# A change to a kernel

A Trainium2 kernel in Tile. Each change is traced through the code before it is run; then its result is given, and at the end why.

## The inputs

From the reference program:

~~~python
D_MODEL = 1024
BATCH = 1
SEQ = 2048
DEPTH = 1
DEC_BATCH = 8
DEC_SEQ = 16
PAST_LEN = 1024
CHUNK = 64
MIX_WIDTH = D_MODEL
RET_WIDTH = MIX_WIDTH // 2
RET_HEADS = 4
RET_HEAD_DIM = RET_WIDTH // RET_HEADS
SSM_WIDTH = MIX_WIDTH - RET_WIDTH
SSM_GROUP = 16
SSM_GROUPS = SSM_WIDTH // SSM_GROUP
SSM_STATE = 64
IN_WIDTH = 4 * RET_WIDTH + 2 * SSM_WIDTH
ROPE_BASE = 10000.0
EPS = 1e-6
DT_MIN = 1e-3
DT_MAX = 1e-1
LAMBDA_RE_MAX = -1e-4
kernel_name = "retnet_s5_parallel_heads_stream_step"
_first_inputs = setup_inputs
_narrow_inputs = setup_inputs
~~~

The reference program's inputs, by name, type and shape:

~~~text
x_prompt: float32 [1, 2048, 1024]
x_sample: float32 [8, 16, 1024]
state_ret: float32 [1, 8, 4, 128, 128]
state_ssm_re: float32 [1, 8, 32, 64]
state_ssm_im: float32 [1, 8, 32, 64]
norm_g: float32 [1, 1024]
w_in: float32 [1, 1024, 3072]
ret_norm_g: float32 [1, 4, 128]
ssm_lambda_re: float32 [1, 32, 64]
ssm_lambda_im: float32 [1, 32, 64]
ssm_log_step: float32 [1, 32]
ssm_b_re: float32 [1, 32, 64, 16]
ssm_b_im: float32 [1, 32, 64, 16]
ssm_c_re: float32 [1, 32, 16, 64]
ssm_c_im: float32 [1, 32, 16, 64]
ssm_d: float32 [1, 512]
w_glu: float32 [1, 512, 512]
b_glu: float32 [1, 512]
w_out: float32 [1, 1024, 1024]
final_norm_g: float32 [1024]
~~~

## The kernel

This version passes the check below. Parts that the changes do not touch are left out, as marked.

~~~python
import math
from contextlib import ExitStack
import numpy as np
import concourse.bass as bass
import concourse.tile as tile
from concourse import mybir
from concourse._compat import with_exitstack
F32 = mybir.dt.float32
F32R = mybir.dt.float32r
BF16 = mybir.dt.bfloat16
F16 = mybir.dt.float16
I32 = mybir.dt.int32
AF = mybir.ActivationFunctionType
OP = mybir.AluOpType
PSUM = bass.MemoryType.PSUM
DRAM = bass.MemoryType.DRAM
D = 1024
NK = 8
NH = 4
EPS = 1e-6
NCOL = 281
CW = 128 * 2 + 24 + NCOL + 16
# ... lines 23 to 33 left out
        sc = 128.0 ** -0.5
# ... lines 35 to 46 left out
    inv = (10000.0 ** (-np.arange(half) / half)).astype(np.float32)
    pos = np.concatenate([np.arange(2048), np.tile(1024 + np.arange(16), 8)]).astype(np.float32)
    ang = (pos[:, None] * inv[None, :]).astype(np.float32).astype(np.float64)
    rot = np.concatenate([np.cos(ang), np.sin(ang)], axis=1)
    return np.eye(128, dtype=np.float32), c.astype(np.float32), rot.astype(np.float32)
@with_exitstack
def kernel_body(ctx: ExitStack, tc: tile.TileContext, eye, cst, rot, x_prompt, x_sample, state_ret,
# ... lines 54 to 57 left out
    dma = nc.sync.dma_start
    act = nc.scalar.activation
    V = nc.vector
    G = nc.gpsimd
    mm = nc.tensor.matmul
    tr = nc.tensor.transpose
    def dap(t, off, ap):
        return bass.AP(tensor=t.tensor, offset=t.offset + off, ap=ap)
    def pool(name, bufs=1, st=ctx, **kw):
        return st.enter_context(tc.tile_pool(name=name, bufs=bufs, **kw))
    def right(name, st):
        return pool(name, st=st, side="right", reuse_waits="tile")
    dr = pool("dr", space=DRAM)
    ps = pool("ps", space=PSUM)
    per = pool("per")
    ctx.enter_context(tc.manual_schedule())
    def pbank(tag, name):
        return ps.tile([128, 512], F32, tag=tag, name=name, bufs=2 if tag in ("pj", "aux") else 1)
    ud = dr.tile([512, 8, NCOL], F32, name="ud")
    gd = dr.tile([512, 8, NCOL], F32, name="gd")
    yd = dr.tile([512, 8, 280], F32, name="yd")
# ... lines 79 to 81 left out
    C = per.tile([128, CW], F32, name="C")
    ident = per.tile([128, 128], F32, name="ident")
# ... lines 84 to 93 left out
    V.memset(epsh, EPS / HS ** 2)
    gcol = per.tile([128, 20], F32, name="gcol")
    ones = per.tile([128, 128], F32, name="ones")
# ... lines 97 to 102 stand in the diff
    def orow(t):
        src = y_prompt if t < 16 else y_sample
        return dap(src, (t * 128 * D) if t < 16 else 0, [[D, 128], [1, D]])
    def rsqrt_col(out, ss, eb, tmp):
        G.tensor_tensor(tmp, ss, eb, OP.add)
        G.tensor_tensor(out, tmp, nhalf, OP.pow)
    class Hn:
# ... lines 110 to 116 stand in the diff
            self.s = s
            j = Sst.rearrange("p h a e -> p (h a e)").bitcast(BF16)
            act(j, self.x, AF.Square, scale=1.0 / (32.0 * HS), accum_out=s[:, 0:1])
            rsqrt_col(s[:, 2:3], s[:, 0:1], epsh, s[:, 1:2])
        def norm(self):
            V.tensor_scalar(self.x, self.x, self.s[:, 2:3], None, OP.mult)
        def half(self, q, bank="aux"):
            p = pbank(bank, "hnps")
# ... lines 125 to 143 stand in the diff
            o = self.raw
            if len(self.src.ap) == 3:
# ... lines 146 to 197 stand in the diff
    pt_ = pool("pt")
    EB = pt_.tile([128, 16, 2, 32], F32, name="EB")
    EA = pt_.tile([128, 16, 2, 9], F32, name="EA")
    h0 = pt_.tile([128, 2, 128], F32, name="h0")
# ... lines 202 to 212 stand in the diff
        def __init__(self):
            self.off, self.named = 0, {}
        def __call__(self, name, shape, bufs=1, share=None):
# ... lines 216 to 230 left out
                v = v.rearrange(f"p ({' '.join(ax)}) -> p {' '.join(ax)}", **{a: d for a, d in zip(ax, shape[1:])})
            return v
    sa = Carve()
# ... lines 234 to 240 stand in the diff
    def head_group(h_):
        return Group([dap(w_in, k * 128 * 3072 + h_ * 128, [[3072, 128], [512, 4], [1, 128]]) for k in range(NK)], h_)
    gu = ug_group(False)
    wu = gu.ws
    smalls = sa("smalls", [32, 4, 128], share="wt")
    Sst = tp.tile([128, 2, 2, 128], F32, name="Sst", bufs=1)
# ... lines 247 to 251 left out
    hns[1].load()
    for k in range(4, NK):
        wu[k].load()
# ... lines 255 to 263 stand in the diff
    def warm_up(n):
        for _ in range(n):
            mm(pw[:, 0:128], warm, warm, start=True, stop=True)
    warm_up(13)
# ... lines 268 to 285 stand in the diff
            for blk in range(2):
# ... lines 287 to 293 stand in the diff
        for i in range(3):
            tr(pt[:, i * 16:(i + 1) * 16], L3[:, i, :], ident[:16, :16])
        Z = sa("Z", [128, 12, 16])
# ... lines 297 to 317 left out
        WS = sa("WS", [128, 6, 192], share="ws")
        def exp_(out, x, n):
            M = 12582912.0 + 127.0
            t0, t1, t2, t3 = (WS[:, i, 0:n] for i in range(4))
# ... lines 322 to 340 left out
        TH = sa("TH", [128, 12, 16])
# ... lines 342 to 350 left out
        CS = sa("CS", [128, 2, 12, 16])
        M0 = 12582912.0
        th = TH.rearrange("p a b -> p (a b)")
        cs, sn = (CS[:, i].rearrange("p a b -> p (a b)") for i in range(2))
        t0, t1, t2, t3, kf, m = (WS[:, i, :] for i in range(6))
        cq, sq = kf, m
# ... lines 357 to 372 left out
        V.scalar_tensor_tensor(t1, t1, 1.0, th, op0=OP.add, op1=OP.mult)
# ... lines 374 to 388 left out
        t0, t1, t2 = z(), z(), z()
# ... lines 390 to 443 left out
        for b4 in range(8):
# ... lines 445 to 489 left out
            src = ka[:, 112:240]
# ... lines 491 to 501 left out
        for E, nmax, i0 in ((EB, 32, 3), (EA, 8, 8)):
# ... lines 503 to 505 left out
            while n <= nmax:
# ... lines 507 to 509 left out
                if 1 < n < nmax:
                    sh = [128, 16, n - 1]
                    ub = [CS[:, r, i, :, None].to_broadcast(sh) for r in range(2)]
# ... lines 513 to 518 stand in the diff
    hns[0].stat()
    gu.square(0)
    hns[0].norm()
# ... lines 522 to 529 left out
    gu.square(4)
    gu.square(5, True)
    hns[1].norm()
# ... lines 533 to 539 stand in the diff
    def rest_smalls():
        p = pbank("st", "smps")
        tr(p[:, 0:4], smalls[0:4, 1, :], ident[:4, :4])
# ... lines 543 to 547 left out
    DT = sa("DT", [64, 8])
    pend_store = []
# ... lines 550 to 571 stand in the diff
        elif cb % 2:
            ev = lambda o_, i_: act(o_, i_, AF.Copy, scale=grp.inv)
        else:
# ... lines 575 to 593 stand in the diff
        mm(ov, w[:, 0, c], hl, start=False, stop=False)
        mm(ov, w[:, 1, c], hh, start=False, stop=k == NK - 1)
    class Step:
        def __init__(self, h_, t, grp):
            self.h, self.t, self.grp, self.ws = h_, t, grp, grp.ws
# ... lines 599 to 605 stand in the diff
            mm(self.pj, hl, w[:, 0, :], start=False, stop=k == NK - 1)
        def r0(self):
            h_, t = self.h, self.t
            pj = self.pj
            ct = rots[:, t, 0:64]
            st_ = rots[:, t, 64:128]
            inv, vs = self.grp.inv, self.grp.vs
            A = tp.tile([128, 2, 2, 64], F32, tag="A", name="A", bufs=1)
            Pm = tp.tile([128, 2, 2, 64], F32, tag="Pm", name="Pm", bufs=1)
# ... lines 615 to 621 stand in the diff
            i = 0 if t < 16 else 1
            act(self.vt, pj[:, 256:384], AF.Copy, scale=vs[:, i:i + 1])
            if t == 16:
# ... lines 625 to 631 stand in the diff
            for q in range(2):
                tr(p[:, q * 128:(q + 1) * 128], self.rot[:, q].rearrange("p a d -> p (a d)"), ident)
            self.qkT = tp.tile([128, 2, 128], F32, name="qkT", bufs=2)
            act(self.qkT, p[:, 0:256].rearrange("p (q n) -> p q n", q=2), AF.Copy)
        def r2(self):
# ... lines 637 to 642 left out
        def stats(self, o):
            h_ = self.h
            s = tp.tile([128, 4], F32, name="ss", bufs=2)
# ... lines 646 to 648 left out
            self.on = tp.tile([128, 128], F32, name="on", bufs=1)
            V.scalar_tensor_tensor(self.on, o, s[:, 2:3], self.gg, op0=OP.mult, op1=OP.mult)
        def r3(self):
            h_, t = self.h, self.t
# ... lines 653 to 668 left out
            self.Sb = tp.tile([128, 8, 128], F32, tag="Sb", name="Sb", bufs=1)
            dma(self.Sb, dap(state_ret, self.h * 16384, [[128, 128], [65536, 8], [1, 128]]))
        def r3s(self):
            h_ = self.h
            Sb = self.Sb
# ... lines 674 to 680 left out
        def state(self, q):
            Sb = self.Sb
            kr = self.rot[:, 1].rearrange("p a d -> p (a d)")
            pst = pbank("st", "sst")[:, 0:256]
            mm(pst, kr[32 * q:32 * q + 32, :], self.v2[32 * q:32 * q + 32].rearrange("p a e -> p (a e)"),
               start=True, stop=True)
            sv = Sb[:, 2 * q:2 * q + 2, :]
            V.scalar_tensor_tensor(sv, sv, float(GAM[self.h] ** 16), pst.rearrange("p (b e) -> p b e", b=2),
                                   op0=OP.mult, op1=OP.add)
            if q == 3:
                dma(dap(rs_sample, self.h * 16384, [[128, 128], [65536, 8], [1, 128]]), Sb)
        def r3s2(self):
            po = pbank("tr", "ots")
            tr(po[:, 0:128], self.oT, ident)
            self.stats(po[:, 0:128])
        def r4(self):
# ... lines 697 to 703 stand in the diff
    stream, hooks = [], {}
    def hook(i, f):
        hooks.setdefault(max(int(i), 0), []).append(f)
    groups = []
    def add_group(grp, first, last):
        groups.append((grp, first, last))
    def add_ug(gate, grp):
        ws = grp.ws
        first = len(stream)
        for ci, (ts, _) in enumerate(chunks):
            t0, nt = ts[0], len(ts)
            if ci == 0 and not gate:
                banks = {}
                def slot(k, t0=t0, nt=nt, banks=banks):
                    if k == 0:
                        for cb, q in enumerate(("pj", "pj", "sc", "o")):
                            banks[cb] = pbank(q, "ups")
                    for cb in range(4):
                        ug_mm(banks[cb], ws[k].t, k, cb, t0, nt)
                for k in range(NK):
                    stream.append(lambda k=k, slot=slot: slot(k))
                for cb in range(4):
                    hook(len(stream) - 1, lambda cb=cb, ci=ci, banks=banks: evac(ci, cb, grp, gate, banks[cb]))
                hook(len(stream) + 3, flush_store)
                continue
            for cb in range(4):
                cur = {}
                def slot(k, cb=cb, t0=t0, nt=nt, cur=cur):
                    if k == 0:
                        cur[0] = pbank("pj", "ups")
                    ug_mm(cur[0], ws[k].t, k, cb, t0, nt)
# ... lines 735 to 741 stand in the diff
        grp = head_group(h_)
        first = len(stream)
        for t in tiles:
            st_ = Step(h_, t, grp)
            st_.at = len(stream)
            seq.append(st_)
            for k in range(NK):
# ... lines 749 to 759 stand in the diff
    PER = 34
# ... lines 761 to 780 stand in the diff
        hook(i + 4, hn.norm)
        hook(i + lat, lambda: hn.half(0))
# ... lines 783 to 785 left out
    for t, i, j in ((2, 0, 4), (3, 2, 6)):
        hook(i, hns[t].stat)
        hook(i + 1, hns[t].norm)
# ... lines 789 to 797 stand in the diff
        hook(64 + 14 * i, lambda t=t, n=n: dma(rots[:, t:t + n, :], dap(rot, t * 16384, [[128, 128], [16384, n], [1, 128]])))
    sp = [None]
    def s5(name, shape, dt=F32, bufs=1):
        return sp[0].tile(shape, dt, tag=name, name=name, bufs=bufs)
    class S5:
        def __init__(self, g):
            self.g = g
# ... lines 805 to 847 left out
        def tables(self, i):
# ... lines 849 to 852 left out
            E = self.E
# ... lines 854 to 884 left out
        def rot1(self, i):
            E = self.E
# ... lines 887 to 916 left out
        def y(self):
            self.py = [pbank("aux", "yps") for e in range(2)]
            for e in range(2):
                o = self.py[e][:, 0:280]
                for i, (a, b) in enumerate(((0, 0), (0, 1), (1, 0))):
                    mm(o, self.wc[:, a, e, :], self.U[:, b, e, 1:NCOL], start=i == 0, stop=False)
# ... lines 923 to 934 stand in the diff
            act(self.gw, self.gw, AF.Tanh, scale=0.7978845608028654)
        def gelu4(self):
# ... lines 937 to 945 left out
        for f, at in ((q.split_v, (-7, -5)), (q.split_u, (-6, -4)), (q.tables, (-2, 0, 2, 4, 6)), (q.rot1, (7, 8, 10, 12)),
                      (q.rot2, (14, 17)), (q.scan, (18, 20)), (q.unrot, (21, 23)), (q.states, (26, 27, 29, 31)),
                      (q.split_c, (28, 32)), (q.split_h, (33, 36))):
# ... lines 949 to 958 left out
    S5END = C1 + PER * 15 + 60
    def ssm_states():
# ... lines 961 to 968 left out
        for r, (dp, ds) in enumerate(((hre_prompt, hre_sample), (him_prompt, him_sample))):
            for e in range(2):
# ... lines 971 to 1026 stand in the diff
                self.p = pbank("aux" if cb % 2 else "pj", "glps")[:, 0:280]
# ... lines 1028 to 1057 stand in the diff
            hook(n, lambda t=t, cb=cb: glus[t].tanh(cb))
            hook(n + (10, 9, 7, 5, 4, 3, 1, 0)[t], lambda t=t, cb=cb: glus[t].gate(cb))
    class Out:
# ... lines 1061 to 1074 stand in the diff
                self.split_o()
# ... lines 1076 to 1106 stand in the diff
            V.tensor_tensor(s[:, 3:4], s[:, 0:1], s[:, 1:2], OP.add)
            rsqrt_col(s[:, 5:6], s[:, 3:4], epsc, s[:, 4:5])
            for c in (slice(0, 512), slice(512, 1024)):
                V.scalar_tensor_tensor(self.r[:, c], self.x[:, c], s[:, 5:6], fg[:, c], op0=OP.mult, op1=OP.mult)
# ... lines 1111 to 1132 left out
    for t in range(8):
        for k in range(NK):
            def slot(t=t, k=k):
                glus[t].mmul(k)
# ... lines 1137 to 1161 stand in the diff
        if t + 1 < 17:
            outs[t + 1].split()
# ... lines 1164 to 1180 left out
def kernel(**inputs):
# ... lines 1182 to 1187 left out
    eye, cst, rot = host_constants()
    arrays, args = {}, []
    for name, a in [("eye", eye), ("cst", cst), ("rot", rot)] + [(n, inputs[n]) for n in _INS]:
        a = _np.ascontiguousarray(a)
        arrays[f"in_{name}_dram"] = a
        args.append(nc.dram_tensor(f"in_{name}_dram", a.shape, _mybir.dt.from_np(a.dtype), kind="ExternalInput").ap())
    for i, shape in enumerate(_OUTS):
        args.append(nc.dram_tensor(f"out_{i}_dram", shape, _mybir.dt.float32, kind="ExternalOutput").ap())
# ... lines 1196 to 1199 left out
~~~

## The check

Each version is built for the chip and then run in the instruction-level simulator with its race detector on. The run must end, and the outputs must be finite and agree with the reference within bounds. A version can fail by a data race, a semaphore race, a deadlock, NaN or inf, wrong values, a read of memory that it has not written, or a refusal by the build. The simulator fills memory that was never written with NaN and refuses most reads of bytes that still belong to an earlier tile. Tile gives a tile its slot at its first write; tiles of one tag take their slots in the order in which the code first writes them, while other ready work may be reordered; a deadlock over slots is found when the kernel is built.

## Change 1, to the kernel above

~~~diff
--- before.py
+++ after.py
@@ -97,6 +97,10 @@
     V.memset(ones, 1.0)
     ngT, rgT, bgT = gcol[:, 0:8], gcol[:, 8:12], gcol[:, 12:16]
     ng2 = per.tile([128, 8], F32, name="ng2")
+    ex = per.tile([128, 64], F32, name="ex")
+    EX, egc, hwg = ex[:, 0:8].bitcast(I32), ex[:, 8:9].bitcast(I32), ex[:, 9:10].bitcast(I32)
+    alc, alz, syc, tsc, icc = ex[:, 16:20], ex[:, 20:21], ex[:, 21:22], ex[:, 22:23], ex[:, 23:24]
+    YS = per.tile([128, 16], F32, name="YS")
     def xrow(t):
         src = x_prompt if t < 16 else x_sample
         return dap(src, (t * 128 * D) if t < 16 else 0, [[D, 128], [1, D]])
@@ -110,7 +114,7 @@
         def __init__(self, t):
             self.t = t
         def load(self):
-            self.x = R1[:, self.t].rearrange("p k l n -> p (k l n)").bitcast(F32)
+            self.x = R(self.t).rearrange("p k l n -> p (k l n)").bitcast(F32)
             dma(self.x, xrow(self.t))
         def stat(self):
             s = xp.tile([128, 4], F32, tag="xs", name="xs", bufs=3)
@@ -125,19 +129,20 @@
             for j in range(4):
                 k = 4 * q + j
                 tr(p[:, j * 128:(j + 1) * 128], self.x[:, k * 128:(k + 1) * 128], ident)
-            hh = R1[:, self.t, 4 * q:4 * q + 4, 0, :]
+            rt = R(self.t)
+            hh = rt[:, 4 * q:4 * q + 4, 0, :]
             pv = p.rearrange("p (k n) -> p k n", k=4)
             act(hh, pv, AF.Copy)
-            V.tensor_tensor(R1[:, self.t, 4 * q:4 * q + 4, 1, :], pv, hh, OP.subtract)
+            V.tensor_tensor(rt[:, 4 * q:4 * q + 4, 1, :], pv, hh, OP.subtract)
     wr = pool("wr", bufs=3)
     nraw = [0]
     def rawtile():
         nraw[0] += 1
         i = (nraw[0] - 1) % 8
-        pl = wr if i < 3 or wr2[0] is None else wr2[0]
+        pl = wr if i < 3 else wr2
         return pl.tile([128, 512], F32, tag="raw", name="raw")
     class Ws:
-        def __init__(self, src, dst, scale=None, group=None):
+        def __init__(self, src, dst, scale, group):
             self.src, self.dst, self.scale, self.group = src, dst, scale, group
         def load(self):
             self.raw = rawtile()
@@ -146,52 +151,65 @@
                 o = o.rearrange("p (a b) -> p a b", b=128)
             dma(o, self.src)
         def split(self):
-            d = self.dst() if callable(self.dst) else self.dst
-            self.t = d
-            hi = d[:, 0, :] if self.group else d[:, 0, :].bitcast(F32)
-            sc = self.group.gs[:, self.scale:self.scale + 1] if self.group else self.scale
-            if sc is not None:
-                act(d[:, 0, :], self.raw, AF.Copy, scale=sc)
-                V.scalar_tensor_tensor(d[:, 1, :], self.raw, sc, hi, op0=OP.mult, op1=OP.subtract)
-            else:
-                act(d[:, 0, :], self.raw, AF.Copy)
-                V.tensor_tensor(d[:, 1, :], self.raw, hi, OP.subtract)
+            d = self.t = self.dst()
+            sc = self.group.gs[:, self.scale:self.scale + 1]
+            act(d[:, 0, :], self.raw, AF.Copy, scale=sc)
+            V.scalar_tensor_tensor(d[:, 1, :], self.raw, sc, d[:, 0, :], op0=OP.mult, op1=OP.subtract)
+    def square(raw, a, vec):
+        j = wr.tile([128, 512], BF16, tag="wv" if vec else "wj", name="wj", bufs=1)
+        if vec:
+            V.scalar_tensor_tensor(j, raw, 1.0, raw, op0=OP.mult, op1=OP.mult, accum_out=a)
+        else:
+            act(j, raw, AF.Square, accum_out=a)
     class Group:
-        def __init__(self, srcs, h_=None):
-            self.ws = [Ws(src, wtile, k, self) for k, src in enumerate(srcs)]
+        def __init__(self, srcs, h_=None, dst=None, norm=True):
+            self.n, self.norm = len(srcs), norm
+            self.ws = [Ws(src, dst(k) if dst else wtile, k if norm else 0, self) for k, src in enumerate(srcs)]
             self.h = h_
             self.gs = None
         def square(self, k, vec=False):
             if self.gs is None:
                 self.c = per.tile([128, 32], F32, tag="gc", name="gc", bufs=2)
                 self.gs, self.ss = self.c[:, 0:8], self.c[:, 8:16]
-            raw, a = self.ws[k].raw, self.ss[:, k:k + 1]
-            j = wr.tile([128, 512], BF16, tag="wv" if vec else "wj", name="wj", bufs=1)
-            if vec:
-                V.scalar_tensor_tensor(j, raw, 1.0, raw, op0=OP.mult, op1=OP.mult, accum_out=a)
-            else:
-                act(j, raw, AF.Square, accum_out=a)
-        def scale(self, bank="aux"):
+            square(self.ws[k].raw, self.ss[:, k:k + 1], vec)
+        def pre(self):
+            if self.norm:
+                V.tensor_tensor(self.ss, self.ss, ng2, OP.mult)
+        def mat(self, bank="sc"):
+            self.p = pbank(bank, "nps")
+            mm(self.p[:, 0:self.n], ones, self.ss[:, 0:self.n], start=True, stop=True)
+        def fin(self):
             c = self.c
-            p = pbank(bank, "nps")
-            V.tensor_tensor(c[:, 24:32], self.ss, ng2, OP.mult)
-            mm(p[:, 0:8], ones, c[:, 24:32], start=True, stop=True)
             n2, hb, eb = c[:, 16:17], c[:, 17:18].bitcast(I32), c[:, 18:20].bitcast(I32)
-            V.tensor_reduce(n2, p[:, 0:8], mybir.AxisListType.X, OP.add)
+            V.tensor_reduce(n2, self.p[:, 0:self.n], mybir.AxisListType.X, OP.add)
             V.tensor_scalar(hb, n2.bitcast(I32), 24, None, OP.logical_shift_right)
             V.tensor_scalar(eb[:, 0:1], hb, -1.0, 204.0, OP.mult, OP.add)
             V.tensor_scalar(eb[:, 1:2], hb, 50.0 - math.log2(HS), None, OP.add)
             V.tensor_scalar(c[:, 20:22].bitcast(I32), eb, 23, None, OP.logical_shift_left)
             self.inv = c[:, 21:22]
-            V.tensor_scalar(self.gs, ngT, c[:, 20:21], None, OP.mult)
-            if self.h is not None:
-                self.vs = per.tile([128, 4], F32, tag="hv", name="hv", bufs=2)
-                V.tensor_scalar(self.vs, C[:, 256 + self.h:272 + self.h:4], self.inv, None, OP.mult)
+            if self.norm:
+                V.tensor_scalar(self.gs, ngT, c[:, 20:21], None, OP.mult)
+            else:
+                V.tensor_copy(self.gs[:, 0:1], c[:, 20:21])
+                V.tensor_copy(hwg, hb)
+                return
+            if self.h is None:
+                V.tensor_copy(egc, eb[:, 0:1])
+                return
+            h_ = self.h
+            self.vs = per.tile([128, 4], F32, tag="hv", name="hv", bufs=2)
+            V.tensor_scalar(self.vs, C[:, 256 + h_:272 + h_:4], self.inv, None, OP.mult)
+            V.tensor_scalar(EX[:, h_:h_ + 1], eb[:, 0:1], -8.0, None, OP.add)
+            V.tensor_scalar(alc[:, h_:h_ + 1].bitcast(I32), EX[:, h_:h_ + 1], 23, None, OP.logical_shift_left)
+        def scale(self, bank="sc"):
+            self.pre()
+            self.mat(bank)
+            self.fin()
     def pump(gen, n=1):
         for _ in range(n):
             if next(gen, None) is None:
                 return
-    stR, stT = (ctx.enter_context(ExitStack()) for _ in range(2))
+    stR = ExitStack()
     wr = pool("wr", bufs=3)
     xp = pool("xp")
     ubp = pool("ubp")
@@ -202,11 +220,14 @@
     R8 = pt_.tile([128, 16], F32, name="R8")
     finp = pt_.tile([128, 2, 16], F32, name="finp")
     fins = pt_.tile([128, 2, 8, 16], F32, name="fins")
-    R1 = right("hn", stR).tile([128, 17, NK, 2, 128], F16, name="R1")
-    ring = pool("ring", bufs=16, st=stR, side="right")
-    rots = right("rots", stT).tile([128, 17, 128], F32, name="rots")
-    tp = right("tp", stT)
-    wr2 = [pool("wr2", bufs=5, st=stT, side="right")]
+    R1a = right("hna", ctx).tile([128, 9, NK, 2, 128], F16, name="R1a")
+    ring = pool("ring", bufs=16, side="right")
+    rots = right("rots", ctx).tile([128, 17, 128], F32, name="rots")
+    tp = right("tp", ctx)
+    wr2 = pool("wr2", bufs=5, side="right")
+    R1b = right("hnb", stR).tile([128, 8, NK, 2, 128], F16, name="R1b")
+    def R(t):
+        return R1a[:, t] if t < 9 else R1b[:, t - 9]
     stP = ctx.enter_context(ExitStack())
     zf = pool("setup", st=stP).tile([128, 8112], F32, name="zf")
     class Carve:
@@ -234,7 +255,7 @@
     for nm, n_ in (("ct", 576), ("wt", 512), ("tw", 576), ("ws", 1152), ("cw", 1024), ("Bm2", 1024)):
         sa(nm, [128, n_])
     wtile = lambda: ring.tile([128, 2, 512], F16, tag="w", name="w")
-    chunks = [((0, 1), 0), ((2, 3), 33), ((4, 5, 6, 7), 65), ((8, 9, 10), 129), ((11, 12, 13), 177), ((14, 15, 16), 225)]
+    chunks = [((0, 1), 0), ((2, 3), 33), ((4, 5), 65), ((6, 7, 8), 97), ((9, 10, 11, 12), 145), ((13, 14, 15, 16), 209)]
     hns = {t: Hn(t) for t in range(17)}
     def ug_group(gate):
         return Group([dap(w_in, k * 128 * 3072 + (2560 if gate else 2048), [[3072, 128], [1, 512]]) for k in range(NK)])
@@ -255,9 +276,8 @@
     dma(smalls[0:4, 1, :], dap(ret_norm_g, 0, [[128, 4], [1, 128]]))
     dma(smalls[0:4, 2, :], dap(b_glu, 0, [[128, 4], [1, 128]]))
     dma(smalls[0:8, 3, 0:64], dap(ssm_d, 0, [[64, 8], [1, 64]]))
-    for t in range(2, 17):
+    for t in range(2, 9):
         hns[t].load()
-    dma(C, cst)
     warm = sa("ct", [128, 576])[:, 0:128]
     V.memset(warm, 0.0)
     pw = pbank("pj", "warm")
@@ -268,18 +288,17 @@
     def idle(n):
         for _ in range(n):
             yield 1
-    def s5_setup():
-        n16 = [128, 16]
-        L3 = sa("L3", [16, 3, 128])
-        ls = sa("ls", [16, 2])
-        hst = sa("hst", [128, 2, 128], share="ct")
+    L3 = sa("L3", [16, 3, 128])
+    ls = sa("ls", [16, 2])
+    hst = sa("hst", [128, 2, 128], share="ct")
+    Bm = sa("Bm", [128, 2, 16, 16], share="Bm2")
+    cn = sa("cn", [128, 2, 2, 128], share="tw")
+    def s5_loads():
         dma(L3[:, 0, :], dap(lam_re, 0, [[128, 16], [1, 128]]))
         dma(L3[:, 1, :], dap(lam_im, 0, [[128, 16], [1, 128]]))
         dma(ls, dap(log_step, 0, [[2, 16], [1, 2]]))
         dma(hst[:, 0, :], dap(state_ssm_re, 0, [[128, 128], [1, 128]]))
         dma(hst[:, 1, :], dap(state_ssm_im, 0, [[128, 128], [1, 128]]))
-        Bm = sa("Bm", [128, 2, 16, 16], share="Bm2")
-        cn = sa("cn", [128, 2, 2, 128], share="tw")
         for r, src in ((0, b_re), (1, b_im)):
             dma(Bm[:, r], dap(src, 0, [[16, 128], [2048, 16], [1, 16]]))
         for r, src in ((0, c_re), (1, c_im)):
@@ -287,7 +306,8 @@
                 for e in range(2):
                     dma(cn[:, r, blk, e * 64:(e + 1) * 64],
                         dap(src, blk * 8 * 2048 + e * 1024, [[2048, 8], [64, 16], [1, 64]]))
-        yield from idle(4)
+    def s5_setup():
+        n16 = [128, 16]
         V.tensor_copy(L3[:, 2, :].rearrange("g (e p) -> g e p", e=2), ls[:, :, None].to_broadcast([16, 2, 64]))
         yield from idle(3)
         pt = pbank("sc", "lamps")
@@ -513,6 +533,10 @@
                     yield from cmul(E[:, :, 0, n + 1:2 * n], E[:, :, 1, n + 1:2 * n], E[:, :, 0, 1:n], E[:, :, 1, 1:n], ub[0], ub[1], sh)
                 yield 1
                 n, i = 2 * n, i + 1
+    s5_loads()
+    for t in range(9, 17):
+        hns[t].load()
+    dma(C, cst)
     setup = s5_setup()
     p = pbank("st", "smps")
     tr(p[:, 0:8], smalls[0:8, 0, :], ident[:8, :8])
@@ -533,7 +557,7 @@
     gu.square(6)
     gu.square(7, True)
     hns[1].half(0, "aux")
-    gu.scale("sc")
+    gu.scale()
     hns[1].half(1, "tr")
     wu[0].split()
     wu[1].split()
@@ -550,22 +574,23 @@
     def flush_store(keep=0):
         while len(pend_store) > keep:
             pend_store.pop(0)()
-    nub, xh = [0], [None]
-    def ubuf(gate):
-        i = nub[0] % 8
-        if gate or i < 4:
-            nub[0] += 1
-            return ubp.tile([128, 560], F32, tag="ub", name="ub", bufs=4)[:, 0:512]
-        if i % 2 == 0:
+    xh = [None]
+    def ubuf(ci, cb, gate):
+        if gate or ci % 2:
+            return ubp.tile([128, 576], F32, tag="ub", name="ub", bufs=4)
+        if cb % 2 == 0:
             xh[0] = xp.tile([128, D], F32, tag="x", name="xu", bufs=2)
-        nub[0] += 1
-        return xh[0][:, 512 * (i % 2):512 * (i % 2) + 512]
+        return xh[0][:, 512 * (cb % 2):512 * (cb % 2) + 512]
     def evac(ci, cb, grp, gate, pj):
         ts, i0 = chunks[ci]
         nt = len(ts)
+        npr, o = nt * 16, 0
         W = nt * 16 + (1 if i0 == 0 else 0)
-        npr, o = nt * 16, 0
-        ub = ubuf(gate).rearrange("p (s j) -> p s j", s=8)
+        if 16 in ts:
+            npr, W = 48, 72
+        elif i0 == 0:
+            o = 1
+        ub = ubuf(ci, cb, gate)[:, 0:W * 8].rearrange("p (s j) -> p s j", s=8)
         dst = gd if gate else ud
         if gate:
             ev = lambda o_, i_: act(o_, i_, AF.Silu, scale=grp.inv)
@@ -575,19 +600,18 @@
             ev = lambda o_, i_: V.tensor_scalar(o_, i_, grp.inv, None, OP.mult)
         if i0 == 0:
             V.memset(ub[:, :, 0:1], 0.0)
-            o = 1
         if 16 in ts:
-            npr, W = 32, 56
-            V.memset(ub[:, :, 32:56].rearrange("p s (b h) -> p s b h", h=3)[:, :, :, 0:1], 0.0)
+            V.memset(ub[:, :, 48:72].rearrange("p s (b h) -> p s b h", h=3)[:, :, :, 0:1], 0.0)
         ev(ub[:, :, o:o + npr].rearrange("p s j -> p j s"), pj[:, :npr * 8].rearrange("p (j s) -> p j s", s=8))
         if 16 in ts:
             for hf in range(2):
-                ev(ub[:, :, 33 + hf:33 + hf + 22:3].rearrange("p s b -> p b s"),
-                   pj[:, 256:384].rearrange("p (b h s) -> p b h s", h=2, s=8)[:, :, hf, :])
-        pend_store.append(lambda: dma(dap(dst, cb * 128 * 8 * NCOL + i0, [[8 * NCOL, 128], [NCOL, 8], [1, W]]), ub[:, :, 0:W]))
+                ev(ub[:, :, 49 + hf:49 + hf + 22:3].rearrange("p s b -> p b s"),
+                   pj[:, 384:512].rearrange("p (b h s) -> p b h s", h=2, s=8)[:, :, hf, :])
+        pend_store.append(lambda: dma(dap(dst, cb * 128 * 8 * NCOL + i0, [[8 * NCOL, 128], [NCOL, 8], [1, W]]), ub))
     def ug_mm(o, w, k, cb, t0, nt):
-        hh = R1[:, t0:t0 + nt, k, 0, :]
-        hl = R1[:, t0:t0 + nt, k, 1, :]
+        rr, q = (R1a, t0) if t0 < 9 else (R1b, t0 - 9)
+        hh = rr[:, q:q + nt, k, 0, :]
+        hl = rr[:, q:q + nt, k, 1, :]
         c = slice(cb * 128, (cb + 1) * 128)
         ov = o[:, :nt * 128].rearrange("p (t n) -> p t n", t=nt)
         mm(ov, w[:, 0, c], hh, start=k == 0, stop=False)
@@ -599,7 +623,8 @@
         def proj(self, k):
             if k == 0:
                 self.pj = pbank("pj", "pj")
-            hh, hl = R1[:, self.t, k, 0, :], R1[:, self.t, k, 1, :]
+            rt = R(self.t)
+            hh, hl = rt[:, k, 0, :], rt[:, k, 1, :]
             w = self.ws[k].t
             mm(self.pj, hh, w[:, 0, :], start=k == 0, stop=False)
             mm(self.pj, hh, w[:, 1, :], start=False, stop=False)
@@ -615,7 +640,7 @@
             for o, c in ((Pm, st_), (A, ct)):
                 V.scalar_tensor_tensor(o.rearrange("p q a d -> p (q a) d"), pj[:, 0:256].rearrange("p (q d) -> p q d", q=4),
                                        inv, c[:, None, :].to_broadcast([128, 4, 64]), op0=OP.mult, op1=OP.mult)
-            self.rot = tp.tile([128, 2, 2, 64], F32, name="rot", bufs=2)
+            self.rot = tp.tile([128, 2, 2, 64], F32, name="rot", bufs=3)
             for a in range(2):
                 G.tensor_tensor(self.rot[:, :, a, :], A[:, :, a, :], Pm[:, :, 1 - a, :], OP.add if a else OP.subtract)
             self.vt = tp.tile([128, 128], F32, name="vt", bufs=2)
@@ -625,7 +650,7 @@
                 self.v2 = tp.tile([128, 2, 128], F32, name="v2", bufs=1)
                 act(self.v2[:, 0, :], pj[:, 256:384], AF.Copy, scale=vs[:, 2:3])
                 act(self.v2[:, 1, :], pj[:, 256:384], AF.Copy, scale=vs[:, 3:4])
-            self.gg = tp.tile([128, 128], F32, name="gg", bufs=2)
+            self.gg = tp.tile([128, 128], F32, name="gg", bufs=3)
             act(self.gg, pj[:, 384:512], AF.Silu, scale=inv)
         def r1(self):
             p = pbank("tr", "qkps")
@@ -697,7 +722,7 @@
             p = pbank("tr", "onps")
             tr(p[:, 0:128], self.on, ident)
             onT = tp.tile([128, 128], F32, name="onT", bufs=2)
-            act(onT, p[:, 0:128], AF.Copy, scale=rgT[:, self.h:self.h + 1])
+            act(onT, p[:, 0:128], AF.Copy, scale=alc[:, self.h:self.h + 1])
             self.onT = onT
         def st(self):
             dma(dap(od, self.t * 65536 + self.h * 128, [[512, 128], [1, 128]]), self.onT)
@@ -735,7 +760,7 @@
                 for k in range(NK):
                     stream.append(lambda k=k, slot=slot: slot(k))
                 hook(len(stream) - 1, lambda cb=cb, ci=ci, cur=cur: evac(ci, cb, grp, gate, cur[0]))
-                hook(len(stream) + (-1 if gate and ci == 5 else 4), flush_store)
+                hook(len(stream) + 4, flush_store)
         add_group(grp, first, len(stream) - NK)
     seq = []
     def add_head(h_, tiles):
@@ -749,11 +774,11 @@
                 stream.append(lambda k=k, st_=st_: st_.proj(k))
         add_group(grp, first, len(stream) - NK)
     add_ug(False, gu)
-    order = [0, 1, 2, 3, 4, 5, 6, 7, 16] + list(range(8, 16))
-    for h_ in range(NH):
+    order = list(range(9)) + [16] + list(range(9, 16))
+    add_head(0, order)
+    add_ug(True, ug_group(True))
+    for h_ in range(1, NH):
         add_head(h_, order)
-    D0 = len(stream)
-    add_ug(True, ug_group(True))
     G0 = len(stream)
     SP0 = 290
     C1 = SP0 + 14
@@ -761,20 +786,20 @@
     for s in seq:
         n = s.at
         hook(n + 7, s.r0)
-        hook(n + 13, s.r1)
-        hook(n + 15, s.r2)
+        hook(n + 15, s.r1)
+        hook(n + 17, s.r2)
         if s.t < 16:
-            hook(n + 21, s.r3)
-            hook(n + 26, s.r4)
-            hook(n + 30, s.st)
+            hook(n + 23, s.r3)
+            hook(n + 28, s.r4)
+            hook(n + 32, s.st)
         else:
             hook(n, s.r3s_load)
-            hook(n + 17, s.r3s)
-            hook(n + 23, s.r3s2)
+            hook(n + 19, s.r3s)
+            hook(n + 25, s.r3s2)
             for q in range(4):
-                hook(n + 18 + 2 * q, lambda s=s, q=q: s.state(q))
-            hook(n + 28, s.r4)
-            hook(n + 31, s.st)
+                hook(n + 20 + 2 * q, lambda s=s, q=q: s.state(q))
+            hook(n + 30, s.r4)
+            hook(n + 33, s.st)
     def prep(t, i, lat, gap=2):
         hn = hns[t]
         hook(i, hn.stat)
@@ -789,9 +814,8 @@
         hook(j, lambda t=t: hns[t].half(0))
         hook(j, lambda t=t: hns[t].half(1))
     hook(9, rest_smalls)
-    for t, i, lat in ((4, 8, 10), (5, 13, 11), (6, 18, 11), (7, 23, 11),
-                      (8, 42, 9), (9, 48, 9), (10, 54, 9), (11, 74, 10), (12, 80, 10), (13, 86, 10),
-                      (14, 106, 10), (15, 112, 10), (16, 118, 10)):
+    for t, i, lat in ((4, 7, 10), (5, 12, 14), (6, 24, 22), (7, 32, 20), (8, 40, 20),
+                      (9, 50, 18), (10, 58, 18), (11, 66, 18), (12, 76, 16), (13, 86, 20), (14, 96, 18), (15, 104, 18), (16, 112, 16)):
         prep(t, i, lat)
     for i in range(5):
         t, n = 4 * i, 1 if i == 4 else 4
@@ -923,12 +947,12 @@
                 for i, (a, b) in enumerate(((0, 0), (0, 1), (1, 0))):
                     mm(o, self.wc[:, a, 2 + e, :], self.hl[:, b, e, 0:280], start=False, stop=i == 2)
         def out(self):
-            self.ys = ubp.tile([128, 560], F32, tag="ub", name="ysb", bufs=4).rearrange("p (e n) -> p e n", e=2)
+            self.ys = ubp.tile([128, 576], F32, tag="ub", name="ysb", bufs=4)[:, 0:560].rearrange("p (e n) -> p e n", e=2)
             for e in range(2):
                 act(self.ys[:, e, :], self.py[e][:, 0:280], AF.Copy)
         def gelu1(self):
             self.gw = s5("gw", [128, 2, 280])
-            act(self.gw, self.ys, AF.Square, scale=0.044715 ** 0.5)
+            act(self.gw, self.ys, AF.Square, scale=0.044715 ** 0.5, accum_out=YS[:, self.g:self.g + 1])
         def gelu2(self):
             V.scalar_tensor_tensor(self.gw, self.gw, 1.0, self.ys, op0=OP.add, op1=OP.mult)
         def gelu3(self):
@@ -971,56 +995,126 @@
                 dma(dap(dp, e * 64, [[128, 16], [1, 64]]), so[:16, e, r * 64:(r + 1) * 64])
                 dma(dap(ds, e * 64, [[128, 128], [1, 64]]), so[:, 2 + e, r * 64:(r + 1) * 64])
     hook(S5END - 12, ssm_states)
-    wo = [[Ws(dap(w_out, k * 128 * D + hf * 512, [[D, 128], [1, 512]]),
-              lambda: zp.tile([128, 2, 512], F32R, tag="wo", name="wo", bufs=16), 0.25 if k >= 4 else None)
-           for k in range(NK)] for hf in range(2)]
-    wgl = [Ws(dap(w_glu, k * 128 * 512, [[512, 128], [1, 512]]),
-              lambda k=k: s5(("U5", "U5", "wc", "hl")[k], [128, 2, 512], F32R, (2, 2, 1, 1)[k])) for k in range(4)]
-    plan = []
+    wgh = {}
+    def wgdst(k):
+        def f():
+            tg = ("wc", "hl")[k // 2]
+            if k % 2 == 0:
+                wgh[tg] = s5(tg, [128, 2, 2, 512], F16)
+            return wgh[tg][:, k % 2]
+        return f
+    gg_ = Group([dap(w_glu, k * 128 * 512, [[512, 128], [1, 512]]) for k in range(4)], dst=wgdst, norm=False)
+    wgl = gg_.ws
+    class Wo:
+        def __init__(self):
+            srcs = [[dap(w_out, k * 128 * D + hf * 512, [[D, 128], [1, 512]]) for k in range(NK)] for hf in range(2)]
+            self.sq = [[Ws(srcs[hf][k], None, k, self) for k in range(NK)] for hf in range(2)]
+            self.ws = [[Ws(srcs[hf][k], wtile, k, self) for k in range(NK)] for hf in range(2)]
+            self.c = None
+        def square(self, hf, k):
+            if self.c is None:
+                self.c = per.tile([128, 64], F32, name="woc")
+                self.gs = self.c[:, 0:8]
+            square(self.sq[hf][k].raw, self.c[:, 16 + 8 * hf + k:17 + 8 * hf + k], hf)
+        def pre(self):
+            c = self.c
+            V.tensor_tensor(c[:, 16:24], c[:, 16:24], c[:, 24:32], OP.add)
+            for _ in range(2):
+                V.tensor_tensor(c[:, 16:20], c[:, 16:20], rgT, OP.mult)
+        def mat(self):
+            self.p = pbank("sc", "nps")
+            mm(self.p[:, 0:8], ones, self.c[:, 16:24], start=True, stop=True)
+        def norms(self):
+            self.hk = self.c[:, 8:16].bitcast(I32)
+            V.tensor_scalar(self.hk, self.p[:, 0:8].bitcast(I32), 24, None, OP.logical_shift_right)
+        def fin(self):
+            c = self.c
+            ck, cm, b = c[:, 32:40], c[:, 40:41], c[:, 48:56].bitcast(I32)
+            V.tensor_tensor(ck, EX, self.hk, OP.subtract)
+            V.tensor_reduce(cm, ck, mybir.AxisListType.X, OP.min)
+            V.tensor_scalar(cm, cm, 77.0, 250.0, OP.add, OP.min)
+            V.tensor_scalar(cm, cm, 4.0, None, OP.max)
+            V.tensor_scalar(b, EX, -1.0, cm, OP.mult, OP.add)
+            V.tensor_scalar(b, b, 127.0, 1.0, OP.add, OP.max)
+            V.tensor_scalar(self.gs.bitcast(I32), b, 23, None, OP.logical_shift_left)
+            V.tensor_tensor(self.gs[:, 0:4], self.gs[:, 0:4], rgT, OP.mult)
+            V.tensor_scalar(c[:, 41:42].bitcast(I32), cm, -1.0, 254.0, OP.mult, OP.add)
+            V.tensor_scalar(icc.bitcast(I32), c[:, 41:42].bitcast(I32), 23, None, OP.logical_shift_left)
+    wog = Wo()
+    yc = ex[:, 32:52]
+    def ymax1():
+        p = pbank("sc", "nps")
+        tr(p[:16, 0:128], YS, ident)
+        V.tensor_reduce(yc[:16, 0:1], p[:16, 0:128], mybir.AxisListType.X, OP.max)
+        V.tensor_scalar(yc[:16, 4:20], ident[:16, :16], yc[:16, 0:1], None, OP.mult)
+    def ymax2():
+        p = pbank("sc", "nps")
+        mm(p[:, 0:16], ones[:16, :], yc[:16, 4:20], start=True, stop=True)
+        V.tensor_reduce(yc[:, 0:1], p[:, 0:16], mybir.AxisListType.X, OP.max)
+        hy, e = yc[:, 1:2].bitcast(I32), yc[:, 2:4].bitcast(I32)
+        V.tensor_scalar(hy, yc[:, 0:1].bitcast(I32), 24, None, OP.logical_shift_right)
+        V.tensor_scalar(e[:, 0:1], hy, -1.0, 201.0, OP.mult, OP.add)
+        V.tensor_scalar(syc.bitcast(I32), e[:, 0:1], 23, None, OP.logical_shift_left)
+        V.tensor_tensor(e[:, 1:2], hy, hwg, OP.add)
+        V.tensor_scalar(e[:, 1:2], e[:, 1:2], -26.0, 1.0, OP.add, OP.max)
+        V.tensor_scalar(tsc.bitcast(I32), e[:, 1:2], 23, None, OP.logical_shift_left)
+        V.tensor_tensor(e[:, 0:1], egc, hy, OP.subtract)
+        V.tensor_scalar(e[:, 0:1], e[:, 0:1], 55.0, 250.0, OP.add, OP.min)
+        V.tensor_scalar(e[:, 0:1], e[:, 0:1], 4.0, None, OP.max)
+        V.tensor_copy(EX[:, 4:8], e[:, 0:1].to_broadcast([128, 4]))
+        V.tensor_scalar(e[:, 0:1], e[:, 0:1], -2.0, None, OP.add)
+        V.tensor_scalar(alz.bitcast(I32), e[:, 0:1], 23, None, OP.logical_shift_left)
     for i in range(1, len(groups)):
         grp = groups[i][0]
         _, f0, l0 = groups[i - 1]
         if i == 1:
-            ld, sq, sc, sp_ = 9, 46, 90, [94 + 8 * k for k in range(8)]
+            ld, sq, sc, sp_ = 9, 46, 88, [98 + 8 * k for k in range(8)]
         else:
-            ld, sq, sc, sp_ = f0 + 8, f0 + 26, f0 + 72, [f0 + 78 + 7 * k for k in range(8)]
+            ld, sq, sc, sp_ = f0 + 8, f0 + 20, f0 + 64, [f0 + 78 + 7 * k for k in range(8)]
         for k in range(8):
             hook(ld + (4 if i == 1 else 5) * k, grp.ws[k].load)
             hook(sq + 5 * k, lambda grp=grp, k=k: grp.square(k))
             hook(sp_[k], grp.ws[k].split)
-        hook(sc, grp.scale)
+        hook(sc, grp.pre)
+        hook(sc + 4, grp.mat)
+        hook(sc + 6, grp.fin)
+    H3 = groups[-1][1]
+    pieces = [(hf, k) for k in range(NK) for hf in range(2)]
+    for j, (hf, k) in enumerate(pieces):
+        hook(H3 + 4 + 3 * j, wog.sq[hf][k].load)
+        hook(H3 + 14 + 3 * j, lambda hf=hf, k=k: wog.square(hf, k))
+    hook(H3 + 64, wog.pre)
+    hook(H3 + 68, wog.mat)
+    hook(H3 + 70, wog.norms)
     for k in range(4):
-        plan.append((S5END + 1 + 3 * k, wgl[k]))
-    for k in range(8):
-        for hf in range(2):
-            plan.append((G0 + 4 + 3 * (2 * k + hf), wo[hf][k]))
-    for j, (n, w) in enumerate(plan):
-        hook(max(n - 12, plan[j - 3][0] if j > 2 else 7), w.load)
-        hook(n, w.split)
+        hook(H3 + 64 + 3 * k, wgl[k].load)
+        hook(H3 + 76 + 3 * k, lambda k=k: gg_.square(k, k % 2))
+    hook(H3 + 88, gg_.pre)
+    hook(H3 + 92, gg_.mat)
+    hook(H3 + 94, gg_.fin)
+    YM = C1 + PER * 15 + 51
+    YM += (4 - YM) % 8
+    hook(YM, ymax1)
+    hook(YM + 3, ymax2)
+    hook(YM + 6, wog.fin)
+    for k in range(4):
+        hook(S5END - 12 + 3 * k, wgl[k].split)
+    W0 = YM + 12
+    for j, (hf, k) in enumerate(pieces):
+        hook(H3 + 90 + 4 * j if j < 4 else max(W0 + 5 * j - 36, H3 + 106), wog.ws[hf][k].load)
+        hook(W0 + 5 * j, wog.ws[hf][k].split)
     class Glu:
         def __init__(self, t):
             self.t, self.th = t, {}
-        def loadz(self):
-            t = self.t
-            dma(zbuf[0][:, :, t, :], dap(yd, t * 280, [[8 * 280, 128], [128 * 8 * 280, 4], [1, 280]]))
         def loadg(self):
             t = self.t
-            pl, tg = (xp, "x") if t < 2 else (zp, "i1")
-            self.g = pl.tile([128, 4, 280], F32, tag=tg, name="gt", bufs=2)
+            self.g = zp.tile([128, 1120], F32, tag="i1", name="gt", bufs=3).rearrange("p (c n) -> p c n", c=4)
             dma(self.g, dap(gd, t * NCOL + 1, [[8 * NCOL, 128], [128 * 8 * NCOL, 4], [1, 280]]))
         def split(self):
-            t = self.t
-            if t % 2:
-                m = zp.tile([128, 4, 2, 280], F32R, tag="mh", name="zhl", bufs=2)
-                self.hl = [m[:, k] for k in range(4)]
-                act(m[:, :, 0, :], zbuf[0][:, :, t, :], AF.Copy)
-                V.tensor_tensor(m[:, :, 1, :], zbuf[0][:, :, t, :], m[:, :, 0, :].bitcast(F32), OP.subtract)
-                return
-            self.hl = [s5(tg, [128, 2, 280], F32R) for tg in ("E5", "gw", "Vs", "dh")]
-            for k, h in enumerate(self.hl):
-                z = zbuf[0][:, k, t, :]
-                act(h[:, 0, :], z, AF.Copy)
-                V.tensor_tensor(h[:, 1, :], z, h[:, 0, :].bitcast(F32), OP.subtract)
+            z = zb[:, :, self.t, :]
+            self.hl = s5("U5", [128, 4, 2, 280], F16, 2)
+            act(self.hl[:, :, 0, :], z, AF.Copy, scale=syc)
+            V.scalar_tensor_tensor(self.hl[:, :, 1, :], z, syc, self.hl[:, :, 0, :], op0=OP.mult, op1=OP.subtract)
         def mmul(self, k2):
             cb, k0 = k2 // 2, 2 * (k2 % 2)
             if k0 == 0:
@@ -1028,30 +1122,31 @@
             p = self.p
             c = slice(cb * 128, (cb + 1) * 128)
             for k in (k0, k0 + 1):
-                wt, hl = wgl[k].t, self.hl[k]
+                wt, hl = wgl[k].t, self.hl[:, k]
                 mm(p, wt[:, 0, c], hl[:, 0, :], start=k == 0, stop=False)
                 mm(p, wt[:, 0, c], hl[:, 1, :], start=False, stop=False)
                 mm(p, wt[:, 1, c], hl[:, 0, :], start=False, stop=k == 3)
         def tanh(self, cb):
             pl, tg, bufs = ([(sp[0], q, 1) for q in ("q0", "q1", "q2", "q3", "Rm", "wv")] + [(ubp, "ub", 4)] * 2)[(4 * self.t + cb) % 8]
             th = self.th[cb] = pl.tile([128, 280], F32, tag=tg, name="th", bufs=bufs)
-            act(th, self.p, AF.Tanh, scale=0.25, bias=bgT[:, cb:cb + 1])
+            act(th, self.p, AF.Tanh, scale=tsc, bias=bgT[:, cb:cb + 1])
         def gate(self, cb):
             th = self.th[cb]
-            z = zbuf[0][:, cb, self.t, :]
+            z = zb[:, cb, self.t, :]
             V.scalar_tensor_tensor(th, th, 1.0, z, op0=OP.add, op1=OP.mult)
             G.tensor_tensor(z, th, self.g[:, cb, :], OP.mult)
-    zbuf = [None]
+    zb = R1a.rearrange("p t k l n -> p (t k l n)").bitcast(F32)[:, 0:8960].rearrange("p (c t n) -> p c t n", c=4, t=8)
+    def loadz(cb):
+        dma(zb[:, cb].rearrange("p t n -> p (t n)"), dap(yd, cb * 128 * 2240, [[2240, 128], [1, 2240]]))
+    for cb, n in enumerate((H3 + 30, H3 + 46, H3 + 62, S5END + 2)):
+        hook(n, lambda cb=cb: loadz(cb))
     glus = [Glu(t) for t in range(8)]
+    hook(G0 - 8, glus[0].split)
+    hook(G0 - 2, glus[1].split)
     for t in range(8):
-        hook(S5END + 1 + (2 * t if t < 2 else 4 + 5 * t), glus[t].loadz)
-    hook(G0 - 3, glus[0].split)
-    hook(G0 + 1, glus[1].split)
-    hook(G0 + 1, glus[0].loadg)
-    hook(G0 + 3, glus[1].loadg)
-    for t in range(6):
-        hook(G0 + 8 * t + 7, glus[t + 2].split)
-        hook(G0 + (4, 5, 31, 37, 44, 51)[t], glus[t + 2].loadg)
+        if t < 6:
+            hook(G0 + 8 * t + 7, glus[t + 2].split)
+        hook(G0 + (1, 1, 2, 18, 25, 31, 37, 44)[t], glus[t].loadg)
     for t in range(8):
         for cb in range(4):
             n = G0 + 8 * t + 2 * cb + 1
@@ -1061,14 +1156,17 @@
         def __init__(self, t):
             self.t = t
         def load(self):
-            self.o = zp.tile([128, 4, 128], F32, name="ot", bufs=2)
+            if self.t % 2:
+                self.o = tp.tile([128, 8, 128], F32, tag="Sb", name="ot", bufs=1)[:, 0:4, :]
+            else:
+                self.o = tp.tile([128, 2, 2, 128], F32, tag="Sst", name="ot", bufs=1).rearrange("p h a e -> p (h a) e")
             dma(self.o, dap(od, self.t * 65536, [[512, 128], [128, 4], [1, 128]]))
             self.x = xp.tile([128, D], F32, tag="x", name="xo", bufs=2)
             dma(self.x, xrow(self.t))
         def split_o(self):
-            m = self.m = zp.tile([128, 8, 2, 128], F32R, tag="mh", name="mh", bufs=2)
+            m = self.m = zp.tile([128, 8, 2, 128], F16, tag="mh", name="mh", bufs=2)
             act(m[:, 0:4, 0, :], self.o, AF.Copy)
-            V.tensor_tensor(m[:, 0:4, 1, :], self.o, m[:, 0:4, 0, :].bitcast(F32), OP.subtract)
+            V.tensor_tensor(m[:, 0:4, 1, :], self.o, m[:, 0:4, 0, :], OP.subtract)
         def split(self):
             t = self.t
             if t > 0:
@@ -1076,31 +1174,31 @@
             m = self.m
             for cb in range(4):
                 if t < 16:
-                    z = zbuf[0][:, cb, :, 16 * t:16 * t + 16].rearrange("p t j -> p j t")
+                    z = zb[:, cb, :, 16 * t:16 * t + 16].rearrange("p t j -> p j t")
                     sh = dict(t=8)
                     mv = m[:, 4 + cb, :, :].rearrange("p l (j t) -> p l j t", t=8)
-                    act(mv[:, 0], z, AF.Copy)
-                    V.tensor_tensor(mv[:, 1], z, mv[:, 0].bitcast(F32), OP.subtract)
+                    act(mv[:, 0], z, AF.Copy, scale=alz)
+                    V.scalar_tensor_tensor(mv[:, 1], z, alz, mv[:, 0], op0=OP.mult, op1=OP.subtract)
                 else:
                     mv = m[:, 4 + cb, :, :].rearrange("p l (b h t) -> p l b h t", h=2, t=8)
                     for hf in range(2):
-                        z = zbuf[0][:, cb, :, 257 + hf:257 + hf + 22:3].rearrange("p t b -> p b t")
-                        act(mv[:, 0, :, hf, :], z, AF.Copy)
-                        V.tensor_tensor(mv[:, 1, :, hf, :], z, mv[:, 0, :, hf, :].bitcast(F32), OP.subtract)
+                        z = zb[:, cb, :, 257 + hf:257 + hf + 22:3].rearrange("p t b -> p b t")
+                        act(mv[:, 0, :, hf, :], z, AF.Copy, scale=alz)
+                        V.scalar_tensor_tensor(mv[:, 1, :, hf, :], z, alz, mv[:, 0, :, hf, :], op0=OP.mult, op1=OP.subtract)
         def mmul(self, i, lo, hi):
             m = self.m
             hf, n, c = lo // 512, hi - lo, slice(lo, hi)
             cw = slice(lo - 512 * hf, hi - 512 * hf)
             p = pbank("aux" if i % 2 else "pj", "outps")[:, 0:n]
             for k in range(NK):
-                w = wo[hf][k].t
+                w = wog.ws[hf][k].t
                 mm(p, m[:, k, 0, :], w[:, 0, cw], start=k == 0, stop=False)
                 mm(p, m[:, k, 0, :], w[:, 1, cw], start=False, stop=False)
                 mm(p, m[:, k, 1, :], w[:, 0, cw], start=False, stop=k == NK - 1)
             if lo == 0:
                 self.s = zp.tile([128, 8], F32, name="fs", bufs=2)
                 self.r = zp.tile([128, D], F32, name="res", bufs=2)
-            V.tensor_tensor(self.x[:, c], p, self.x[:, c], OP.add)
+            V.scalar_tensor_tensor(self.x[:, c], p, icc, self.x[:, c], op0=OP.mult, op1=OP.add)
             act(self.r[:, c], self.x[:, c], AF.Square, scale=1.0 / 32.0, accum_out=self.s[:, i:i + 1])
         def fin(self):
             s = self.s
@@ -1137,25 +1235,20 @@
             stream.append(slot)
     zp = None
     for i, slot in enumerate(stream):
-        if i == D0 + 40:
-            wr2[0] = None
-            stT.close()
         if i == G0:
             stR.close()
             zp = right("zp", ctx)
         slot()
         for f in hooks.pop(i, ()):
             f()
-        if i == S5END:
-            zbuf[0] = pool("zb").tile([128, 4, 8, 280], F32, name="zb")
-        if 34 <= i < SP0 and i % 10 not in (1, 4, 7):
+        if 20 <= i < SP0 and (i - 20) * 180 // (SP0 - 20) != (i - 19) * 180 // (SP0 - 20):
             pump(setup)
         if i == SP0:
             assert next(setup, None) is None
             stP.close()
             sp[0] = pool("s5", st=stP)
     assert not hooks, hooks
-    fg = zp.tile([128, D], F32, tag="i1", name="fg", bufs=2)
+    fg = zp.tile([128, D], F32, tag="i1", name="fg", bufs=3)
     dma(fg, dap(final_g, 0, [[0, 128], [1, D]]))
     outs[0].split()
     for t in range(17):
~~~

### Trace

**Step 1, the hunks in order.**
- New `per` tiles `ex` [128,64] and `YS` [128,16].
- `R1` splits into `R1a` (tiles 0-8) and `R1b` (9-16), reached by `R(t)`.
- `Ws` always scales by `group.gs`; `Group.scale` becomes `pre`, `mat` (bank "sc") and `fin`; `alc`, `EX`, `egc`, `hwg` are written there.
- `ring`, `rots`, `tp`, `wr2` live to the end; only `R1b` is freed at `G0`, and `zp` follows.
- New `chunks`; `ubuf` chooses by `ci`; `ub` is 576 wide; `s5_loads` leaves the generator.
- `rot` and `gg` get 3 buffers, r1 to st move two slots later, the gate group moves after head 0, and prep times change.
- W_glu and W_out become fp16 with power-of-two scales (`syc`, `tsc`, `alz`, `icc`); `zb` is a view of `R1a`.
- `i1` has 3 buffers; `ot` uses tags "Sb" and "Sst".

**Step 2, stream positions.** ug u takes 8 + 5·4·8 = 168 slots. Head 0 is 168-303, gate (6·4·8 = 192) is 304-495, heads 1-3 start at 496, 632 and 768. So `H3` = 768, `G0` = 904, `C1` = 304, `S5END` = 874. `YM` starts at 865 and `(4 - 865) % 8` is 3, giving 868; `W0` = 880.

**Step 3, chunks.** The columns are 33, 32, 32, 48, 64, then 48 + 24 = 72; starts 0, 33, 65, 97, 145, 209; 209 + 72 = 281 = NCOL. No chunk crosses tile 8 to 9: (6,7,8) slices `R1a[6:9]`, (9..12) `R1b[0:4]`, (13..16) `R1b[4:8]`. In the last, `pj[:, 384:512]` is tile 16, and `49+hf : 71+hf : 3` gives eight columns ending at 70 or 71. The 512-wide x halves serve chunks 0, 2, 4, needing 264, 256 and 512. The 576-wide `ub` meets 72·8 exactly.

**Step 4, are the tiles normalised before their chunk?** In `prep`, second halves land two slots after the first. Tile 5 is ready at 28 (chunk at 40), tile 8 at 62 (72), tile 12 at 94 (104), tile 16 at 130 (136). Each precedes its reader.

**Step 5, does `loadz` overwrite `R1a` while head 3 still reads it?** Each `zb` channel block is 2240 fp32 and each tile 1024 fp32. Block 0 covers tiles 0-2 and loads at 798, while tile 3 projects (792-799). Block 1 covers 2-4, at 814 (tile 5). Block 2 covers 4-6, at 830 (tile 7). Block 3 covers 6-8, at 876, after tile 8 ended at 839. The total of 8960 fits 9216. For data, block 2 needs S5 group 11, which begins near 678; block 3 loads at `S5END + 2`. The `yd` store hooks are left out.

**Step 6, can the single "sc" bank deadlock between `mat` and `fin`?** Another "sc" write emitted between them, followed by its own VectorE read ahead of `fin`, would close a cycle. Every hooked `mat` is at residue 4 modulo 8 and its reader at 6 (92/94, f0+68/f0+70, 836/838, 860/862). `ymax1` (868) and `ymax2` (871) each read their bank inside their own hook. The bodies of r2, S5 and much of setup are left out, so only the printed residues close this.

**Step 7, raw slots (eight in rotation).** `wog.sq` piece j loads at 772+3j and squares at 782+3j; piece 8 loads at 796, after piece 0 squared at 782. `wgl[k]` loads from 832, replacing pieces 8 to 11 squared from 806 on. `wog.ws` j = 4..7 load at 874, 874, 874, 879; the `wgl` splits they replace are at 862, 865, 868, 871. For j ≥ 8 the load comes four slots after split j-8. No load precedes its release.

**Step 8, ring slots.** W_out splits 0-7 (880-915) replace head 2's weights, finished at 768. Split 8 is at 920, after head 3's last projection at 903. Sound.

**Step 9, are the scales written before use?** At 862 `gg_.fin` is hooked before `wgl[0].split`, so `gs` comes first. `hwg` (862) precedes `ymax2` (871). `EX[:, 4:8]` at 871 precedes `wog.fin` at 874, before split 880. `alc` column h is written before head h begins. `YS` column 15 comes from the last `gelu1`, whose hook is left out; `YM` is 54 slots after that group's base, and the loss of that margin cannot be shown.

**Step 10, are the powers right?** `syc` is 2^(74-hy) and the W_glu scale 2^(77-hw), product 2^(151-hy-hw); `tsc` is 2^(hy+hw-153), so the net is the old 0.25. `alz` is 2^(EX-2-127), again the old 0.25. For W_out, b = 127 + cm - EX, so operand and weight multiply to 2^(cm-127), and `icc` has exponent field 254 - cm, its inverse. `rgT` moved into `gs[0:4]`, and the two multiplications in `pre` square it for the norm.

**Step 11, fp16 range.** The W_out norm after scaling is at most about 2^14.5. For z, |y| is bounded by the square root of the `YS` sum over 0.21; with the doubling and `syc` this is near 2^14.7. Gated z reaches about 2^14.2 and heads about 2^15. All stay under 65504. Hi plus lo keeps about 22 bits.

**Step 12, two-slot delays.** `vt` has two buffers: r3 of t and r0 of t+2 both fall at n+23, but `seq` hooks t first, so the reader is emitted first. `rot`'s third buffer covers `state(3)` at n+26, before reuse at n+31. `on` for tile 16 is read at n+30 and rewritten at n+31.

**Step 13, end phase.** `i1`: glu 3's load at G0+18 follows glu 0's last gate at G0+17; likewise 25/24, 31/30, 37/36, 44/43. `U5` split t+2 comes after t's last matmul. `zp` needs 3·4480 + 2·4096 + 2·4096 plus small tiles, near 30 KB, in `R1b`'s 32768 bytes. `R1b` is the top right pool when closed.

**Step 14, space and setup.** Resident growth is a few KiB (`tp` 1536, `ub` 256, `ex`, `YS`, `woc`); the full total cannot be formed. Setup gets 180 pumps where 179 sufficed, and four idle yields are gone. `hst` shares "ct" with `warm`, but the printed `warm_up(13)` precedes `s5_loads`.

**Step 15, weighing.** No printed line fails. The riskiest access is `zb` over live `R1a`, closed by `(H3 + 30, H3 + 46, H3 + 62, S5END + 2)`. Residual risk lies in left-out users of "sc", the last `gelu1` hook and total space. The forecast is a pass.

Verdict before the run: it passes the check (chance of passing: 77 in 100).

### Result

The version passed the check.

## Why change 1 passed

A near version deadlocked:

~~~text
DeadlockException: Deadlock detected!
Tile gg_2607 (needed by I-2608, InstActivation from kernel.py::654) is waiting for a slot of tag 'gg' (without tag= or offset=, a tile's tag is its name) of pool 'tp' (bufs=2); all of that tag's slots are held by gg_2444, gg_2524.
If the tiles on a line above must be live at the same time, raise bufs= for their tag or give some of them another tag.
  line 1290, in kernel: with _tile.TileContext(nc) as tc:
~~~

From that version to this one:

~~~diff
--- before.py
+++ after.py
@@ -641,5 +641,5 @@
                 V.scalar_tensor_tensor(o.rearrange("p q a d -> p (q a) d"), pj[:, 0:256].rearrange("p (q d) -> p q d", q=4),
                                        inv, c[:, None, :].to_broadcast([128, 4, 64]), op0=OP.mult, op1=OP.mult)
-            self.rot = tp.tile([128, 2, 2, 64], F32, name="rot", bufs=2)
+            self.rot = tp.tile([128, 2, 2, 64], F32, name="rot", bufs=3)
             for a in range(2):
                 G.tensor_tensor(self.rot[:, :, a, :], A[:, :, a, :], Pm[:, :, 1 - a, :], OP.add if a else OP.subtract)
@@ -651,5 +651,5 @@
                 act(self.v2[:, 0, :], pj[:, 256:384], AF.Copy, scale=vs[:, 2:3])
                 act(self.v2[:, 1, :], pj[:, 256:384], AF.Copy, scale=vs[:, 3:4])
-            self.gg = tp.tile([128, 128], F32, name="gg", bufs=2)
+            self.gg = tp.tile([128, 128], F32, name="gg", bufs=3)
             act(self.gg, pj[:, 384:512], AF.Silu, scale=inv)
         def r1(self):
@@ -1109,6 +1109,5 @@
         def loadg(self):
             t = self.t
-            pl, tg, n = (xp, "x", 2) if t < 2 else (zp, "i1", 3)
-            self.g = pl.tile([128, 1120], F32, tag=tg, name="gt", bufs=n).rearrange("p (c n) -> p c n", c=4)
+            self.g = zp.tile([128, 1120], F32, tag="i1", name="gt", bufs=3).rearrange("p (c n) -> p c n", c=4)
             dma(self.g, dap(gd, t * NCOL + 1, [[8 * NCOL, 128], [128 * 8 * NCOL, 4], [1, 280]]))
         def split(self):
@@ -1148,5 +1147,5 @@
         if t < 6:
             hook(G0 + 8 * t + 7, glus[t + 2].split)
-        hook((S5END + 4, S5END + 6, G0 + 1, G0 + 2, G0 + 3, G0 + 31, G0 + 37, G0 + 44)[t], glus[t].loadg)
+        hook(G0 + (1, 1, 2, 18, 25, 31, 37, 44)[t], glus[t].loadg)
     for t in range(8):
         for cb in range(4):
~~~

It holds where the two-slot delay meets the buffers of `tp`. `r0` writes `gg` at n+7, and `stats` reads it through `V.scalar_tensor_tensor(self.on, o, s[:, 2:3], self.gg, ...)`. For tile 16 that read comes in `r3s2`, moved by `hook(n + 25, s.r3s2)`. The step two places later runs `r0` at n+16+7 = n+23. With two buffers its `gg` needs tile 16's slot, two slots before the reader is written.

Before the change `r3s2` also stood at n+23 and was hooked first, because tile 16 comes earlier in `seq`. Ordinary tiles now come to that same tie: `r3` moves from n+21 to n+23 and is hooked first.

The near version kept `bufs=2`, and the build stopped: gg_2607, needed by I-2608, an activation, waits while gg_2444 and gg_2524 hold the slots. The message does not name the steps; likely they are tile 16, tile 9 and, waiting, tile 10. Likely `stats` also needs the Scalar engine, queued behind the blocked Silu; those lines are left out.

`name="gg", bufs=3` moves the reuse to `r0` three steps on, n+31, after n+25. That a slot is taken at the first write in code order is the stated Tile behaviour; that its last reader must not be queued behind the waiter is inferred from it and the message.

On a chip. No chip run of this version is shown, and a pass in the simulator leaves that open.

The trace in hindsight. The forecast was right. Step 12 is nearest: it counts `vt`, `rot` and `on` and notes that "`rot`'s third buffer covers `state(3)` at n+26", but never counts `gg`, whose third buffer closes the shown deadlock; step 15 instead ranks `zb` riskiest. The message names neither `rot` nor the `loadg` lines, which the repair also changes, and no run with only one of these changed back is shown. Steps 6, 9 and 14 rest partly on left-out lines; the pass settles for this build their doubts over "sc", the last `gelu1` hook and space.

To carry over. When a change delays pipeline stages by some slots, compare for every rotating tag the slot of its latest reader, special steps such as tile 16 included, with the slot where the step `bufs` places later first writes it.
